# Arena layout of the expert phase: the order of the combine-weight buffer `gw` and the selection buffer `selg`

A Trainium2 kernel in raw Bass, reviewed for correctness before it was run.

## The reference

~~~python
import jax, jax.numpy as jnp
from jax import lax
import numpy as np
D_MODEL = 1024
BATCH = 1
SEQ = 256
DEPTH = 1
DEC_BATCH = 1
DEC_SEQ = 32
PAST_LEN = 128
CHUNK = 64
D_MIX = D_MODEL
HGRN_WIDTH = D_MIX // 2
HGRN_KDIM = 128
HGRN_HEADS = HGRN_WIDTH // HGRN_KDIM
HGRN_VDIM = HGRN_WIDTH // HGRN_HEADS
CONV_CH = D_MIX - HGRN_WIDTH
CONV_WIDTH = 31
IN_COLS = 4 * HGRN_WIDTH + 2 * CONV_CH
N_EXPERTS = 32
TOP_K = 4
D_FF = D_MODEL
SWIGLU_LIMIT = 7.0
SWIGLU_ALPHA = 1.702
PLE_DIM = 256
MOE_BLOCK = 128
EPS = 1e-6
kernel_name = 'hybrid_hgrn2_conformer_moe_stream_step'
def _rmsnorm(x, g):
    x32 = x.astype(jnp.float32)
    y = x32 * lax.rsqrt(jnp.mean(x32 * x32, axis=-1, keepdims=True) + EPS)
    return y.astype(x.dtype) * g
def _layernorm(x, g, b):
    x32 = x.astype(jnp.float32)
    mu = jnp.mean(x32, axis=-1, keepdims=True)
    var = jnp.mean(jnp.square(x32 - mu), axis=-1, keepdims=True)
    return ((x32 - mu) * lax.rsqrt(var + EPS)).astype(x.dtype) * g + b
def _hgrn2_scan(q, logf, k, v, s0, chunk):
    bsz, t, h, _ = q.shape
    dv = v.shape[-1]
    n = t // chunk
    def to_chunks(a):
        return a.reshape(bsz, n, chunk, h, a.shape[-1]).transpose(1, 0, 3, 2, 4)
    causal = jnp.tril(jnp.ones((chunk, chunk), dtype=bool))[:, :, None]
    def step(s, xs):
        qc, gc, kc, vc = xs
        b = jnp.cumsum(gc, axis=2)
        decay = jnp.exp(jnp.where(causal, b[:, :, :, None, :] - b[:, :, None, :, :], -jnp.inf))
        scores = jnp.einsum('bhtk,bhsk,bhtsk->bhts', qc, kc, decay)
        o = jnp.einsum('bhts,bhsv->bhtv', scores, vc) + jnp.einsum('bhtk,bhkv->bhtv', qc * jnp.exp(b), s)
        b_last = b[:, :, -1:, :]
        s_new = jnp.exp(b_last[:, :, 0, :])[..., None] * s + jnp.einsum('bhsk,bhsv->bhkv', kc * jnp.exp(b_last - b), vc)
        return s_new, o
    s_fin, o = lax.scan(step, s0, (to_chunks(q), to_chunks(logf), to_chunks(k), to_chunks(v)))
    return o.transpose(1, 0, 3, 2, 4).reshape(bsz, t, h, dv), s_fin
def _moe(x2d, w_router, b_router, w_gate_up, b_gate_up, w_down, b_down):
    n_tok, d = x2d.shape
    logits = (x2d @ w_router + b_router).astype(jnp.float32)
    top_val, top_idx = lax.top_k(logits, TOP_K)
    gates = jax.nn.softmax(top_val, axis=-1).astype(x2d.dtype)
    n_assign = n_tok * TOP_K
    flat_e = top_idx.reshape(n_assign)
    order = jnp.argsort(flat_e)
    sorted_e = flat_e[order]
    tok = order // TOP_K
    counts = jnp.bincount(flat_e, length=N_EXPERTS)
    padded = ((counts + MOE_BLOCK - 1) // MOE_BLOCK) * MOE_BLOCK
    pad_end = jnp.cumsum(padded)
    pad_start = pad_end - padded
    grp_start = jnp.cumsum(counts) - counts
    dest = pad_start[sorted_e] + (jnp.arange(n_assign) - grp_start[sorted_e])
    n_blocks = -(-n_assign // MOE_BLOCK) + N_EXPERTS
    rows = n_blocks * MOE_BLOCK
    xs = jnp.zeros((rows, d), x2d.dtype).at[dest].set(x2d[tok])
    block_e = jnp.minimum(jnp.searchsorted(pad_end, jnp.arange(n_blocks) * MOE_BLOCK, side='right'), N_EXPERTS - 1)
    def expert_block(args):
        xb, e = args
        gu = xb @ w_gate_up[e] + b_gate_up[e]
        gate = jnp.minimum(gu[:, :D_FF], SWIGLU_LIMIT)
        up = jnp.clip(gu[:, D_FF:], -SWIGLU_LIMIT, SWIGLU_LIMIT)
        hid = (up + 1.0) * (gate * jax.nn.sigmoid(SWIGLU_ALPHA * gate))
        return hid @ w_down[e] + b_down[e]
    ys = lax.map(expert_block, (xs.reshape(n_blocks, MOE_BLOCK, d), block_e)).reshape(rows, d)
    w_sorted = gates.reshape(n_assign)[order]
    return jnp.zeros_like(x2d).at[tok].add(w_sorted[:, None] * ys[dest])
def _layer(x, pe, s0, conv_buf, chunk, lb, norm_mix, w_in, hgrn_norm, conv_w, conv_b, conv_ln_g, conv_ln_b,
           w_out, norm_ffn, w_router, b_router, w_gate_up, b_gate_up, w_down, b_down, w_ple, norm_ple, w_ple_gate):
    bsz, t, _ = x.shape
    h = _rmsnorm(x, norm_mix)
    proj = h @ w_in
    q, fz, inp, g, u_a, u_b = jnp.split(
        proj, [HGRN_WIDTH, 2 * HGRN_WIDTH, 3 * HGRN_WIDTH, 4 * HGRN_WIDTH, 4 * HGRN_WIDTH + CONV_CH], axis=-1)
    def heads(a):
        return a.astype(jnp.float32).reshape(bsz, t, HGRN_HEADS, -1)
    lb_h = lb.reshape(HGRN_HEADS, HGRN_KDIM)
    f = lb_h + (1.0 - lb_h) * jax.nn.sigmoid(heads(fz))
    o, s_new = _hgrn2_scan(heads(q), jnp.log(f), 1.0 - f, heads(inp), s0.astype(jnp.float32), chunk)
    o = _rmsnorm(o, hgrn_norm.reshape(HGRN_HEADS, HGRN_VDIM).astype(jnp.float32))
    o = o.reshape(bsz, t, HGRN_WIDTH).astype(x.dtype) * jax.nn.silu(g)
    u = u_a * jax.nn.sigmoid(u_b)
    upad = jnp.concatenate([conv_buf.astype(u.dtype), u], axis=1)
    c = lax.conv_general_dilated(upad, conv_w[:, None, :], window_strides=(1,), padding='VALID',
                                 dimension_numbers=('NWC', 'WIO', 'NWC'), feature_group_count=CONV_CH) + conv_b
    new_buf = upad[:, -(CONV_WIDTH - 1):]
    c = jax.nn.silu(_layernorm(c, conv_ln_g, conv_ln_b))
    x = x + jnp.concatenate([o, c], axis=-1) @ w_out
    x = x + _moe(_rmsnorm(x, norm_ffn).reshape(bsz * t, D_MODEL), w_router, b_router,
                 w_gate_up, b_gate_up, w_down, b_down).reshape(bsz, t, D_MODEL)
    x = x + jax.nn.sigmoid(_rmsnorm(x, norm_ple) @ w_ple_gate) * (pe @ w_ple)
    return x, s_new.astype(x.dtype), new_buf
def setup_inputs(seed: int = 0) -> dict:
    key = jax.random.key(seed)
    ks = jax.random.split(key, 32)
    f32 = jnp.float32
    def nrm(k, shape, scale):
        return jax.random.normal(k, shape, f32) * scale
    def gain(k, shape):
        return 1.0 + nrm(k, shape, 0.05)
    return {
        'x_prompt': nrm(ks[0], (BATCH, SEQ, D_MODEL), 1.0),
        'x_sample': nrm(ks[1], (DEC_BATCH, DEC_SEQ, D_MODEL), 1.0),
        'state_hgrn': nrm(ks[2], (DEPTH, DEC_BATCH, HGRN_HEADS, HGRN_KDIM, HGRN_VDIM), 0.5),
        'cache_conv': nrm(ks[3], (DEPTH, DEC_BATCH, CONV_WIDTH - 1, CONV_CH), 0.5),
        'p_prompt': nrm(ks[4], (DEPTH, BATCH, SEQ, PLE_DIM), 1.0),
        'p_sample': nrm(ks[5], (DEPTH, DEC_BATCH, DEC_SEQ, PLE_DIM), 1.0),
        'norm_mix': gain(ks[6], (DEPTH, D_MODEL)),
        'w_in': nrm(ks[7], (DEPTH, D_MODEL, IN_COLS), D_MODEL ** -0.5),
        'hgrn_lb_logits': nrm(ks[8], (DEPTH + 1, HGRN_WIDTH), 0.5),
        'hgrn_norm': gain(ks[9], (DEPTH, HGRN_WIDTH)),
        'conv_w': nrm(ks[10], (DEPTH, CONV_WIDTH, CONV_CH), CONV_WIDTH ** -0.5),
        'conv_b': nrm(ks[11], (DEPTH, CONV_CH), 0.01),
        'conv_ln_g': gain(ks[12], (DEPTH, CONV_CH)),
        'conv_ln_b': nrm(ks[13], (DEPTH, CONV_CH), 0.01),
        'w_out': nrm(ks[14], (DEPTH, D_MIX, D_MODEL), D_MIX ** -0.5),
        'norm_ffn': gain(ks[15], (DEPTH, D_MODEL)),
        'w_router': nrm(ks[16], (DEPTH, D_MODEL, N_EXPERTS), D_MODEL ** -0.5),
        'b_router': nrm(ks[17], (DEPTH, N_EXPERTS), 0.01),
        'w_gate_up': nrm(ks[18], (DEPTH, N_EXPERTS, D_MODEL, 2 * D_FF), D_MODEL ** -0.5),
        'b_gate_up': nrm(ks[19], (DEPTH, N_EXPERTS, 2 * D_FF), 0.01),
        'w_down': nrm(ks[20], (DEPTH, N_EXPERTS, D_FF, D_MODEL), D_FF ** -0.5),
        'b_down': nrm(ks[21], (DEPTH, N_EXPERTS, D_MODEL), 0.01),
        'w_ple': nrm(ks[22], (DEPTH, PLE_DIM, D_MODEL), PLE_DIM ** -0.5),
        'norm_ple': gain(ks[23], (DEPTH, D_MODEL)),
        'w_ple_gate': nrm(ks[24], (DEPTH, D_MODEL, D_MODEL), D_MODEL ** -0.5),
        'norm_final': gain(ks[25], (D_MODEL,)),
    }
def reference(x_prompt, x_sample, state_hgrn, cache_conv, p_prompt, p_sample, norm_mix, w_in, hgrn_lb_logits,
              hgrn_norm, conv_w, conv_b, conv_ln_g, conv_ln_b, w_out, norm_ffn, w_router, b_router, w_gate_up,
              b_gate_up, w_down, b_down, w_ple, norm_ple, w_ple_gate, norm_final):
    lb_all = jnp.cumsum(jax.nn.softmax(hgrn_lb_logits.astype(jnp.float32), axis=0), axis=0)
    bp = x_prompt.shape[0]
    s0_prompt = jnp.zeros((bp, HGRN_HEADS, HGRN_KDIM, HGRN_VDIM), jnp.float32)
    buf0_prompt = jnp.zeros((bp, CONV_WIDTH - 1, CONV_CH), x_prompt.dtype)
    sample_len = x_sample.shape[1]
    yp, ys = x_prompt, x_sample
    sp_list, cp_list, ss_list, cs_list = [], [], [], []
    for l in range(DEPTH):
        params = (norm_mix[l], w_in[l], hgrn_norm[l], conv_w[l], conv_b[l], conv_ln_g[l], conv_ln_b[l], w_out[l],
                  norm_ffn[l], w_router[l], b_router[l], w_gate_up[l], b_gate_up[l], w_down[l], b_down[l],
                  w_ple[l], norm_ple[l], w_ple_gate[l])
        yp, sp, cp = _layer(yp, p_prompt[l], s0_prompt, buf0_prompt, CHUNK, lb_all[l], *params)
        ys, ss, cs = _layer(ys, p_sample[l], state_hgrn[l], cache_conv[l], sample_len, lb_all[l], *params)
        sp_list.append(sp)
        cp_list.append(cp)
        ss_list.append(ss)
        cs_list.append(cs)
    y_prompt = _rmsnorm(yp, norm_final)
    y_sample = _rmsnorm(ys, norm_final)
    return (y_prompt, y_sample, jnp.stack(sp_list), jnp.stack(cp_list), jnp.stack(ss_list), jnp.stack(cs_list))
_drawn_inputs = setup_inputs
def setup_inputs(seed=0):
    import zlib
    import numpy as np
    out = dict(_drawn_inputs(seed))
    spreads = {}
    factors = {'b_gate_up': 8.0, 'b_down': 8.0, 'norm_ple': 7.537}
    for name, (base, spread) in spreads.items():
        noise = np.random.default_rng([zlib.crc32(name.encode()), seed]).standard_normal(out[name].shape)
        drawn = base * np.exp(spread * noise) if base else spread * noise
        out[name] = __import__('jax').numpy.asarray(drawn.astype(out[name].dtype))
    for name, factor in factors.items():
        out[name] = (out[name] * factor).astype(out[name].dtype)
    return out
~~~

## The kernel before

This version failed with a data race:

~~~text
RaceCondition: Single-core race (core 0)
WRITE(arena) without proper synchronization with prior op READ(arena) which is PE instruction #622, but this WRITE is only synchronized with PE instructions through #610.
Prior Instruction I-1070 :  PE Matmult out=[dt.float32@ps_set+1536:[[4096, 128], [1, 288]]] in=[dt.float32@arena_set+8106:[[15248, 128], [1, 288]], dt.float32@cst_set+256:[[738, 128], [1, 128]]] start_tensor_calc=False stop_tensor_calc=True tile_size=(128, 128) tile_position=(0, 0)  update:S[mean_mm]++1
Current Instruction I-2802 : DVE Memset wait:S[out_done]>=64 out=[dt.float32@arena_set+496112:[[15248, 32], [1, 288]]] mode=Const constant=0 
~~~

Parts that the change does not touch are left out, as marked.

~~~python
from contextlib import ExitStack
import numpy as np
import concourse.bass as bass
from concourse import mybir
ALU = mybir.AluOpType
ACT = mybir.ActivationFunctionType
F32 = mybir.dt.float32
BF16 = mybir.dt.bfloat16
I32 = mybir.dt.int32
U32 = mybir.dt.uint32
AX = mybir.AxisListType.X
P = 128
D = 1024
DC = D // P
NB = 3
SEQ, DEC = 256, 32
T = SEQ + DEC
ROWS = [P, P, DEC]
H, KD = 4, 128
W = H * KD
CW = 31
PAD = CW - 1
UP = PAD + SEQ + PAD + DEC
CV = UP - PAD
CH = 32
NCH = T // CH
HALVES = [16, 8, 4, 2, 1]
NLEV = len(HALVES) + 1
E = 32
TOPK = 4
SLOTS = 64
PAIRS = E // 2
OVER = 4
LIST = 24
MORE = SEQ * TOPK // SLOTS + DEC * TOPK // SLOTS
RING = 6
UNIT = 4096
LEAD = 9
PER = 12
EARLY = 5
FREE = 5
SMALL = 1080
EPS = 1e-6
LIMIT, ALPHA = 7.0, 1.702
TINY = 2.0 ** -64
C_ID, C_TRI, C_ONE, C_IOTA, C_MASK, C_EYE, C_OVER = 0, 128, 256, 384, 448, 640, 674
C_END = C_OVER + OVER * PAIRS
R_MIX, R_FFN, R_PLE, R_LB, R_CB, R_LG, R_LBI, R_HN, R_END = 0, 8, 16, 24, 32, 36, 40, 44, 48
R_XG = R_END + CW * H
def constants():
    c = np.zeros((P, C_END), np.float32)
    c[:, C_ID:C_ID + P] = np.eye(P)
    c[:, C_TRI:C_TRI + P] = np.triu(np.ones((P, P)), 1)
    c[:, C_ONE:C_ONE + P] = 1.0
    c[:, C_IOTA:C_IOTA + SLOTS] = np.arange(SLOTS)
    s = np.arange(P)[:, None] % CH
    t = np.arange(CH)[None, :]
    masks = [(s == t)]
    for m in HALVES:
        masks.append((s // (2 * m) == t // (2 * m)) & (s % (2 * m) < m) & (t % (2 * m) >= m))
    c[:, C_MASK:C_MASK + NLEV * CH] = np.concatenate(masks, 1)
    c[:96, C_EYE:C_EYE + E] = np.arange(96)[:, None] % E == np.arange(E)[None, :]
    c[:, C_OVER:] = OVER * PAIRS - np.arange(OVER * PAIRS)
    return c
class Own:
    def __init__(self, engine, semaphore):
        self.engine, self.semaphore, self.count = engine, semaphore, 0
    def inc(self, ins):
        ins.then_inc(self.semaphore, 1)
        self.count += 1
        return self.count
    def link(self, ins):
        self.engine.wait_ge(self.semaphore, self.inc(ins))
def convolve(V, own, chunks, taps, U, out, par, done, ready):
    for w in taps:
        for cc in chunks:
            tap = par[:, R_END + w * H + cc:R_END + w * H + cc + 1]
            if w:
                own.engine.wait_ge(own.semaphore, done[cc])
            if w == 0:
                ins = V.tensor_scalar(out[:, cc, :], U[:, cc, 0:CV], tap, par[:, R_CB + cc:R_CB + cc + 1],
                                      ALU.mult, ALU.add)
            elif w < CW - 1:
                ins = V.scalar_tensor_tensor(out=out[:, cc, :], in0=U[:, cc, w:w + CV], scalar=tap,
                                             in1=out[:, cc, :], op0=ALU.mult, op1=ALU.add)
            else:
                V.scalar_tensor_tensor(out=out[:, cc, 0:SEQ], in0=U[:, cc, w:w + SEQ], scalar=tap,
                                       in1=out[:, cc, 0:SEQ], op0=ALU.mult, op1=ALU.add)
                ins = V.scalar_tensor_tensor(out=out[:, cc, SEQ:T], in0=U[:, cc, w + CV - DEC:w + CV],
                                             scalar=tap, in1=out[:, cc, CV - DEC:CV], op0=ALU.mult, op1=ALU.add)
            if w < CW - 1:
                done[cc] = own.inc(ins)
            else:
                ins.then_inc(ready, 1)
def program(nc, a, o):
    with ExitStack() as ctx:
        def sb(name, cols, dt=F32):
            return ctx.enter_context(nc.sbuf_tensor(name, [P, cols], dt))
        def sem(name):
            return ctx.enter_context(nc.semaphore(name))
        ps = ctx.enter_context(nc.psum_tensor("ps", [P, 8, 512], F32))
        ring = sb("ring", RING * UNIT)
        cst = sb("cst", C_END)
        par = sb("par", R_XG + DC)
        acc = sb("acc", NB * D)
        ple = sb("ple", NB * D)
        xs = sb("xs", 2 * 3 * D // 2)
        sam = sb("sam", D // 2)
        bias = sb("bias", D)
        small = sb("small", SMALL)
        tbl = sb("tbl", 32, I32)
        pT = sb("pT", 2 * T)
        def cs(at, n, rows=P):
            return cst[0:rows, at:at + n]
        ident, tri, ones = cs(C_ID, P), cs(C_TRI, P), cs(C_ONE, P)
        used = [0]
        def sm(n):
            used[0] += n
            assert used[0] <= SMALL, used[0]
            return small[:, used[0] - n:used[0]]
        def blocks(x, b=NB):
            return x.rearrange("p (b n) -> p b n", b=b)
        lbt, oml, lb_m, lb_e = sm(H), sm(H), sm(H), sm(2 * H)
        dec = blocks(sm(H * NCH), H)
        ss, rstd, rs4, brow = sm(NB), sm(NB), sm(1), sm(E)
        hss, hrs = sm(NB * H), sm(NB * H)
        lg, top, topf = blocks(sm(NB * E)), blocks(sm(NB * 8)), blocks(sm(NB * 8))
        topi = blocks(sm(NB * 8).bitcast(U32))
        wts, wsum, ntop = blocks(sm(NB * TOPK)), sm(NB), sm(NB)
        msk4 = sm(4 * E)
        msk, gat, htmp = blocks(msk4[:, 0:NB * E]), blocks(sm(NB * E)), blocks(sm(NB * E))
        posm = blocks(sm(NB * (E + 2)))
        cnt, pmax, over = sm(E), sm(PAIRS), sm(OVER * PAIRS)
        lst, lblk, lcode = sm(LIST), sm(LIST), sm(LIST)
        cur, curg, curw = blocks(sm(NB * 2)), blocks(sm(NB * 2)), blocks(sm(NB * 2))
        ARENA = 15248
        arena = sb("arena", ARENA)
        at = [0]
        def ar(n):
            at[0] += n
            assert at[0] <= ARENA, at[0]
            return arena[:, at[0] - n:at[0]]
        hT = ar(DC * T).rearrange("p (c t) -> p c t", c=DC)
        mixT = hT
        qf, kf, cf = ar(H * T), ar(H * T), ar(H * T)
        U_flat = ar(H * UP)
        U = blocks(U_flat, H)
        cacc = blocks(ar(H * CV), H)
        Qd, Kd = ar(H * T), ar(H * T)
        KdT_flat = ar(NB * W)
        KdT = blocks(KdT_flat)
        St = [ar(W), ar(W)]
        So = ar(W)
        lev = ar(H * T)
        tails = Kd[0:PAD, 0:2 * W]
        par_rows = cacc[:, 0, 0:2 * P]
        gain_rows = cacc[0:4, 1, 0:2 * P]
        crow = Kd[0:PAD, 0:W]
        A_Q = DC * T
        A_CONV = A_Q + 3 * H * T + H * UP
        A_QD = A_CONV + H * CV
        A_ST = A_QD + 2 * H * T + NB * W
        junk1 = arena[:, A_QD:A_QD + D]
        reset = KdT_flat[:, 0:H * T]
        csq = blocks(U_flat[:, 0:H * T], H)
        Ss = sam[:, 0:W]
        sel = blocks(sam[:, 0:NB * P])
        ubs = KdT_flat[:, 0:H * T]
        xn = blocks(ple[:, :])
        v, g = blocks(ple[:, 0:NB * W]), blocks(ple[:, NB * W:2 * NB * W])
        ple3, X2 = blocks(ple[:, :]), blocks(acc[:, :])
        lq, lk = xs[:, 0:H * T], xs[:, H * T:2 * H * T]
        og = blocks(arena[:, A_Q:A_Q + NB * W])
        osq = blocks(arena[:, A_Q + NB * W:A_Q + 2 * NB * W])
        pr = blocks(xs[:, 2 * H * T:2 * H * T + NB * 256])
        score = xs[:, 2 * H * T:2 * H * T + NB * H * CH].rearrange("p (b h t) -> p b h t", b=NB, h=H)
        stmp = xs[:, 2 * H * T + NB * H * CH:3072].rearrange("p (b h t) -> p b h t", b=NB, h=H)
        croot = xs[:, 2016:2016 + T]
        xn2 = blocks(xs[:, 0:NB * D])
        junk2 = arena[:, A_CONV:A_CONV + D]
        wr = arena[:, A_QD:A_QD + DC * E]
        braw = xs[0:96, 0:2 * D]
        bres = arena[0:96, A_ST:A_ST + D]
        def h4(x):
            return blocks(x, H)
        at2 = [A_CONV]
        def ex(n):
            at2[0] += n
            assert at2[0] <= ARENA, at2[0]
            return arena[:, at2[0] - n:at2[0]]
        xT = blocks(ex(D), DC)
        gw = ex(T)
        selg = blocks(ex(NB * P))
        oneh = ex(P // 2).bitcast(BF16)
        ex(D - T - NB * P - P // 2)
        gbuf, sgm, ubuf = ex(D), ex(D), ex(D)
        xdec = pT[:, 0:2 * P]
        hidT = blocks(ex(D), DC)
        ybuf = ex(D)
        eye = cst[:, C_EYE:C_EYE + E + 2]
        gate0 = blocks(arena[:, 0:DC * W], DC)
        h3T = blocks(arena[:, A_CONV:A_CONV + DC * T], DC)
        sg = blocks(arena[:, A_CONV + DC * T:A_CONV + DC * T + NB * D])
        gate1 = blocks(arena[:, DC * W:DC * W + EARLY * W], EARLY)
        junk3, nfin = xs[:, 0:D], xs[:, D:2 * D]
        biasb = bias[:, :].bitcast(BF16)
        def pcol(at, n):
            return par[:, at:at + n]
        def by_token(at, n, t):
            return par[:, at:at + n].unsqueeze(2).broadcast_to([P, n, t])
        S = {n: sem(n) for n in (
            "cst_in", "x_in0", "x_in1", "x_in2", "par_in", "w_in_head", "aux_in", "p_in", "raw_in",
            "gate_in", "wr_in", "bd_in", "nfin_in",
            "dve", "pool", "act",
            "par_mm", "lb_sub", "sq", "nvar", "nsqrt", "xn_ready", "xt_mm", "ht_ready", "pt_mm", "pt_ready",
            "proj_mm", "ubsig_ready", "u_ready", "f_sig", "q_ready", "v_ready", "gsig_ready", "g_ready",
            "f_ready", "lnf_ready", "c_ready", "ec_ready", "ed_ready", "edx_ready", "qd_ready", "kd_ready",
            "lev_neg", "lev_exp", "lev_q", "lev_k", "lev_mm", "lev_done", "kdt_mm", "kdt_ready",
            "um_mm", "st_ready", "o_mm", "osq_ready", "gated", "hvar", "hsqrt", "mixa_ready", "mixa_mm", "mixa_copied",
            "conv_ready", "mean_mm", "csq_ready", "var_mm", "cvar",
            "csqrt", "cn_ready", "csig_ready", "mixc_ready", "tail_mm", "tail_ready",
            "out_mm", "x2_ready", "pl_mm", "xn2_ready", "xt2_mm", "lg_mm", "top_ready",
            "wexp", "msk_ready", "gat_ready", "pos_mm", "table_ready", "gT_mm", "wr_ready", "x2_lo", "x2_hi", "bias_ready", "zero_ready",
            "gw_zero",
            "unit_done", "oneh_ready", "sel_cur", "sel_ready", "selg_cur", "selg_ready",
            "gath_mm", "xt_ev", "gate_ready", "sig_ready", "up_ready", "gs_ready", "hid_ready", "hidt_mm",
            "hidt_ev", "y_ev", "gw_mm", "gw_ev", "comb_mm", "comb_add",
            "rs4_ready", "x3t_mm", "h3_ready", "pg_mm", "pg_sig", "x4_ready", "y_ready0", "y_ready1", "y_ready2",
            "y_scaled", "last_rstd", "out_done")}
        S["pl_ready"] = [sem(f"pl_ready{i}") for i in range(6)]
        full = [sem(f"ring_full{i}") for i in range(RING)]
        def slot(u):
            return ring[:, (u % RING) * UNIT:(u % RING + 1) * UNIT]
        block = ctx.enter_context(nc.Block())
        outs = {n: o[i] for i, n in enumerate(("yp", "ys", "sp", "cp", "ss", "cs"))}
        GROUPS = [1, 0, 5, 4, 2, 3]
        PROJ_DONE = [4, 8, 12, 16, 19, 22]
        O_BANK = (6, 7, 0)
        T3_BANK = (6, 7, 0, 1, 2, 3)
        PG_BANK = (4, 5, 6, 7, 0, 1)
        PL_BANK = (3, 4, 3, 4, 7, 6)
        X_BANK = ((1, 2), (5, 6), (7, 0))
        ROW_OF = [(a["x_prompt"], 0), (a["x_prompt"], P), (a["x_sample"], 0)]
        @block.sync
        def _(sp):
            for b in range(NB):
                src, r = ROW_OF[b]
                sp.dma_start(X2[0:ROWS[b], b, :], src[0, r:r + ROWS[b], :]).then_inc(S[f"x_in{b}"], 16)
            sp.dma_start(cst[:, :], a["consts"]).then_inc(S["cst_in"], 16)
            at_row = 0
            rows = par_rows[:, 0:P]
            for name, n in (("norm_mix", 8), ("norm_ffn", 8), ("norm_ple", 8), ("hgrn_lb_logits", 8),
                            ("conv_b", 4), ("conv_ln_g", 4), ("conv_ln_b", 4), ("hgrn_norm", 4)):
                sp.dma_start(rows[at_row:at_row + n, :],
                             a[name].rearrange("l (c p) -> (l c) p", p=P)).then_inc(S["par_in"], 16)
                at_row += n
            sp.dma_start(gain_rows, a["norm_ffn"].rearrange("l (k n) -> (l k) n", n=2 * P)).then_inc(S["par_in"], 16)
            sp.dma_start(par_rows[0:CW * H, P:2 * P],
                         a["conv_w"].rearrange("l w (c p) -> (l w c) p", p=P)).then_inc(S["par_in"], 16)
            def w_in(u, lo, hi, done):
                sp.dma_start(slot(u).rearrange("p (c n) -> p c n", c=DC)[:, :, lo:hi],
                             a["w_in"][0, :, GROUPS[u] * W + lo:GROUPS[u] * W + hi].rearrange(
                                 "(c p) n -> p c n", p=P)).then_inc(done, 16)
            w_in(0, 0, W // 2, S["w_in_head"])
            for r in range(3):
                sp.dma_start(braw[r * E:(r + 1) * E, :], a["b_gate_up"][0]).then_inc(S["raw_in"], 16)
            w_in(0, W // 2, W, full[0])
            for u in range(1, 6):
                w_in(u, 0, W, full[u])
            for n in range(2):
                u = 6 + n
                sp.wait_ge(S["proj_mm"], PROJ_DONE[u - RING])
                sp.dma_start(slot(u).rearrange("p (c n) -> p c n", c=DC),
                             a["w_out"][0, :, n * W:(n + 1) * W].rearrange("(c p) n -> p c n", p=P)
                             ).then_inc(full[u % RING], 16)
            sp.wait_ge(S["proj_mm"], PROJ_DONE[2])
            sp.dma_start(slot(8)[:, 0:2 * D].rearrange("p (c n) -> p c n", c=2),
                         a["w_ple"][0].rearrange("(c p) n -> p c n", p=P)).then_inc(full[8 % RING], 16)
            def expert_unit(j, pair2, k):
                if k < 8:
                    e, r = k // 4, k % 4 * 2 * P
                    src = a["w_gate_up"][0, bass.ds(pair2 + e, 1), r:r + 2 * P, :].rearrange(
                        "o (p c) n -> p (o c n)", c=2)
                else:
                    e, r = (k - 8) // 2, k % 2 * 4 * P
                    src = a["w_down"][0, bass.ds(pair2 + e, 1), r:r + 4 * P, :].rearrange(
                        "o (p c) n -> p (o c n)", c=4)
                sp.dma_start(slot(LEAD + k), src).then_inc(full[(LEAD + k) % RING], 16)
            before = {0: ("proj_mm", PROJ_DONE[3]), 1: ("proj_mm", PROJ_DONE[4]), 2: ("proj_mm", PROJ_DONE[5]),
                      3: ("out_mm", 6), 4: ("out_mm", 6), 5: ("pl_mm", 6)}
            for k in range(PER):
                if k in before:
                    sp.wait_ge(S[before[k][0]], before[k][1])
                else:
                    sp.wait_ge(S["unit_done"], k - RING + 1)
                expert_unit(0, 0, k)
            with sp.Fori(1, PAIRS) as j:
                for k in range(PER):
                    sp.wait_ge(S["unit_done"], j * PER + (k - RING + 1))
                    expert_unit(j, j * 2, k)
            sp.wait_ge(S["table_ready"], 1)
            n_more = sp.value_load(tbl[0:1, 0:1], min_val=0, max_val=MORE)
            with sp.If(n_more > 0):
                with sp.Fori(0, n_more) as i:
                    pair2 = sp.value_load(tbl[0:1, bass.ds(i + 1, 1)], min_val=0, max_val=E - 2)
                    for k in range(PER):
                        sp.wait_ge(S["unit_done"], i * PER + (PAIRS * PER + k - RING + 1))
                        expert_unit(i + PAIRS, pair2, k)
            steps = n_more + PAIRS
            sp.wait_ge(S["unit_done"], steps * PER + (1 - RING))
            sp.dma_start(slot(LEAD)[:, 0:(DC - EARLY) * W].rearrange("p (c n) -> p c n", n=W),
                         a["w_ple_gate"][0, EARLY * P:D, W:2 * W].rearrange("(c p) n -> p c n", p=P)
                         ).then_inc(full[LEAD % RING], 16)
            sp.wait_ge(S["gath_mm"], steps * 2 + 2)
            sp.dma_start(nfin, a["norm_final"].rearrange("(o n) -> o n", o=1).broadcast_to([P, D])
                         ).then_inc(S["nfin_in"], 16)
            for b in range(NB):
                sp.wait_ge(S[f"y_ready{b}"], 1)
                dst = outs["yp"][0, b * P:(b + 1) * P, :] if b < 2 else outs["ys"][0]
                sp.dma_start(dst, sg[0:ROWS[b], b, :]).then_inc(S["out_done"], 16)
            sp.wait_ge(S["out_done"], 16 * 7)
        @block.tensor
        def _(pe):
            mm, tr = nc.tensor.matmul, nc.tensor.transpose
            pe.wait_ge(S["cst_in"], 16)
            pe.wait_ge(S["par_in"], 16 * 10)
            tr(ps[:, 0, 0:R_END], par_rows[0:R_END, 0:P], cs(C_ID, R_END, R_END))
            tr(ps[:, 0, 64:64 + CW * H], par_rows[0:CW * H, P:2 * P],
               cs(C_ID, CW * H, CW * H))
            for r in range(2):
                t = tr(ps[:, 0, 256 + r:256 + DC:2], gain_rows[:, r:2 * P:2], cs(C_ID, 4, 4))
            t.then_inc(S["par_mm"], 1)
            for b in range(NB):
                n = ROWS[b]
                pe.wait_ge(S["xn_ready"], b + 1)
                for c in range(DC):
                    t = tr(ps[:, 2 + 2 * b + c // 4, (c % 4) * n:(c % 4 + 1) * n],
                           xn[0:n, b, c * P:(c + 1) * P], cs(C_ID, n, n))
                    if c % 4 == 3:
                        t.then_inc(S["xt_mm"], 1)
            def turn_frames():
                pe.wait_ge(S["p_in"], 16 * NB)
                for c in range(2):
                    for b in range(NB):
                        tr(ps[:, 1 + c, b * P:b * P + ROWS[b]], pr[0:ROWS[b], b, c * P:(c + 1) * P],
                           cs(C_ID, ROWS[b], ROWS[b]))
                pe.wait_ge(S["aux_in"], 16 * 3)
                for cc in range(H):
                    t = tr(ps[:, 2, T + cc * PAD:T + (cc + 1) * PAD], crow[:, cc * P:(cc + 1) * P],
                           cs(C_ID, PAD, PAD))
                t.then_inc(S["pt_mm"], 1)
            ROUND = (0, 3, 4, 5, 6, 7)
            reader = [(S["f_sig"], n + 1) for n in range(4)] + [(S["q_ready"], n + 1) for n in range(4)] + \
                     [(S["ubsig_ready"], n + 1) for n in range(4)] + [(S["u_ready"], n + 1) for n in range(4)]
            def free_bank(t):
                if t >= 6:
                    pe.wait_ge(*reader[t - 6])
                return ROUND[t % 6]
            def columns(u, part=range(4)):
                w = slot(u).rearrange("p (c n) -> p c n", c=DC)
                for cc in part:
                    if u == 0 and cc == 0:
                        pe.wait_ge(S["w_in_head"], 16)
                    elif cc == (2 if u == 0 else 0):
                        pe.wait_ge(full[u], 16)
                    bank = free_bank(4 * u + cc)
                    for k in range(DC):
                        t = mm(ps[:, bank, 0:T], w[:, k, cc * P:(cc + 1) * P], hT[:, k, :],
                               start=(k == 0), stop=(k == DC - 1))
                    t.then_inc(S["proj_mm"], 1)
            def row_block(src, w, b, bank, ks, last, w_from=0):
                for k in ks:
                    if b < 2:
                        t = mm(ps[:, bank, :], src[:, k, b * P:(b + 1) * P], w[:, k - w_from, :],
                               start=(k == 0), stop=(k == last), skip_group_check=True)
                    else:
                        for q in range(4):
                            t = mm(ps[q * DEC:(q + 1) * DEC, bank, 0:P], src[:, k, SEQ:T],
                                   w[:, k - w_from, q * P:(q + 1) * P], start=(k == 0), stop=(k == last),
                                   tile_position=(0, q * DEC), skip_group_check=True)
                return t
            def level(l):
                lqs, lks = (qf, kf) if l == 0 else (lq, lk)
                if l:
                    pe.wait_ge(S["lev_q"], l)
                    pe.wait_ge(S["lev_k"], l)
                else:
                    pe.wait_ge(S["kd_ready"], 1)
                    pe.wait_ge(S["q_ready"], 4)
                if l >= 2:
                    pe.wait_ge(S["lev_done"], l - 1)
                out = ps[:, 1 + l % 2, 0:NB * H * CH].rearrange("p (b h t) -> p b h t", b=NB, h=H)
                for i in range(NCH):
# ... lines 394 to 511 left out
            TB = ((3, 4), (1, 2), (5, 6))
# ... lines 513 to 556 left out
            G, PP, QQ = 0, 4, 6
# ... lines 558 to 594 left out
            def step(j):
# ... lines 596 to 653 left out
                for b in range(NB):
                    t = tr(ps[:, QQ + 1, b * P:b * P + ROWS[b]], selg[0:ROWS[b], b, :],
                           cs(C_ID, ROWS[b], ROWS[b]))
                t.then_inc(S["gw_mm"], 1)
# ... lines 658 to 706 left out
        def _(act):
# ... lines 708 to 735 left out
            ROUND = (0, 3, 4, 5, 6, 7)
# ... lines 737 to 937 left out
        def _(dve):
            V = nc.vector
# ... lines 940 to 966 left out
            link(V.tensor_tensor(lb_m, pcol(R_LB, H), pcol(R_LB + H, H), ALU.max))
            V.tensor_tensor(blocks(lb_e, 2), blocks(pcol(R_LB, 2 * H), 2),
                            lb_m.unsqueeze(1).broadcast_to([P, 2, H]), ALU.subtract).then_inc(S["lb_sub"], 1)
            def columns_with_gain(dst, b, done, ready, banks, gain):
# ... lines 971 to 1217 left out
            link(V.tensor_copy(topf, topi))
            chosen = selg.rearrange("p b (k e) -> p b k e", k=TOPK)
            link(V.tensor_tensor(chosen, cs(C_IOTA, E).unsqueeze(1).unsqueeze(1).broadcast_to([P, NB, TOPK, E]),
                                 topf[:, :, 0:TOPK].unsqueeze(3).broadcast_to([P, NB, TOPK, E]), ALU.is_equal))
# ... lines 1222 to 1237 left out
            FIRST = 0
# ... lines 1239 to 1249 left out
            def weigh(j, pair2, offset):
                place(curg, pair2, offset)
                V.tensor_copy(curw, columns_of(pair2, gat)).then_inc(S["selg_cur"], 1)
                dve.wait_ge(S["selg_cur"], j * 2 + 1)
                sel = selg.rearrange("p b (e s) -> p (b e) s", e=2)
                V.tensor_tensor(sel, iota_s, per_slot(curg), ALU.is_equal).then_inc(S["selg_cur"], 1)
                dve.wait_ge(S["selg_cur"], j * 2 + 2)
# ... lines 1257 to 1403 left out
INS = ["x_prompt", "x_sample", "state_hgrn", "cache_conv", "p_prompt", "p_sample", "norm_mix", "w_in",
# ... lines 1405 to 1407 left out
OUTS = [(1, SEQ, D), (1, DEC, D), (1, 1, H, KD, KD), (1, 1, PAD, W), (1, 1, H, KD, KD), (1, 1, PAD, W)]
def kernel(**inputs):
# ... lines 1410 to 1415 left out
    for name, x in given.items():
        arrays[f"in_{name}"] = x
        aps[name] = nc.dram_tensor(f"in_{name}", x.shape, mybir.dt.from_np(x.dtype), kind="ExternalInput").ap()
    for i, shape in enumerate(OUTS):
        outs.append(nc.dram_tensor(f"out_{i}", shape, F32, kind="ExternalOutput").ap())
# ... lines 1421 to 1424 left out
~~~

## The change

The kernel reuses one SBUF arena for the mixer phase and then for the expert phase. The combine weights `gw` are partly zeroed early on the vector engine, while the convolution norm still reads its accumulator `cacc`. Allocating `selg` before `gw` moves `gw` past the end of `cacc`, onto columns of `Qd` that the output matmuls have finished with. `selg` is first written after routing, so it can take the columns that `cacc` holds until later.

~~~diff
--- before.py
+++ after.py
@@ -188,10 +188,10 @@
             at2[0] += n
             assert at2[0] <= ARENA, at2[0]
             return arena[:, at2[0] - n:at2[0]]
         xT = blocks(ex(D), DC)
+        selg = blocks(ex(NB * P))
         gw = ex(T)
-        selg = blocks(ex(NB * P))
         oneh = ex(P // 2).bitcast(BF16)
         ex(D - T - NB * P - P // 2)
         gbuf, sgm, ubuf = ex(D), ex(D), ex(D)
         xdec = pT[:, 0:2 * P]
~~~

## The check

The check is the build for the chip, then a run in the instruction-level simulator with its race detector on. The run must end, and the outputs must be finite and agree with the reference within bounds. The ways it can end:

A. it passes
B. a data race: two accesses to the same memory (SBUF, PSUM or DRAM) that nothing orders, a PSUM bank conflict among them
C. a semaphore race: a wait that different increments can meet, or an increment or clear that is not ordered with a wait and can change what the wait sees
D. deadlock or hang: instructions wait on each other for ever, whether the build finds the cycle, the simulator stops, or the run times out
E. NaN or inf turns up in an output or on the way
F. wrong values: finite, but they differ from the reference by more than the check allows
G. a read of memory that was never written or still holds another tile's data, or an access out of bounds
H. the build refuses the kernel: no space, an operand or instruction that the hardware rules do not allow, or a check of the builder such as low-precision accumulation
I. the chip stops the program with an error

## The review, before the run

**Addresses.** `A_CONV` = 2304 + 3456 + 1392 = 7152, `A_QD` = 7152 + 4·318 = 8424 and `A_ST` = 12264. `xT` takes 7152–8176.

- Before: `gw` 8176–8464, `selg` 8464–8848.
- After: `selg` 8176–8560, `gw` 8560–8848.
- `oneh` stays at 8848, and the padding and all later buffers keep their places. The sizes still sum to `D`, so no assertion can fire.

**The reported race.** The PE read at 8106 for 288 columns is `cacc[:, 3, 0:T]`, ending at 8394. The DVE memset at partition 32, column 8176, is the old `gw`. The new `gw` starts 136 columns past the end of `cacc`, so this pair is gone.

**`Qd` under the new `gw`.** `Qd` spans 8424–9576. Its last PE readers should be the `o_mm` matmuls. Counting PE instructions from the visible loops puts these before about #600, and the memset is ordered with PE through #610. This looks safe, though the `o_mm` code is hidden.

**`junk1`.** It covers 8424–9448 and looks like scratch for the first norm. Later dependencies should cover it.

**`selg` in its new place.** `chosen = selg.rearrange(...)` is written after top-k. By then DVE has waited for the logits, which follow every use of `cacc` and `wr`. Inside the steps, `weigh`, the PE transposes and `gw_mm` use the same semaphores as before. This is safe.

**Final phase.** `h3T` covers 7152–9456, so it contained both buffers before and still does. Their order inside it should not matter.

**`wr`, the place that deserves the least trust.** `wr = arena[:, A_QD:A_QD + DC * E]` is 8424–8680 on all 128 partitions. The new `gw` overlaps it on 8560–8680. That is 120 columns, reaching from row chunk 4 to chunk 7 of the router weights. The old `gw` overlapped only 8424–8464, so the swap triples the shared area.

The memset must run before the router. DVE must later wait on `out_mm` to form X2, which would order it well past PE #622. The failure report shows it ordered only through #610. So at the memset, `wr` is not yet read by `lg_mm`, and one of three things holds:

- The `wr` DMA (`wr_in`) or its scaling (`wr_ready`) overlaps the memset with no wait between them, which is a race. The memset's visible wait is `out_done >= 64`. That counts the state and cache output DMAs, not `wr_in`.
- `wr` is complete and ordered before the memset. Zeros then replace router weights on the memset partitions, and routing is wrong.
- `wr` is loaded later and ordered after the memset. Rows of `gw` meant to be zero then hold weights for tokens 0–119. This is harmless only if the matching rows of `ybuf` are zero.

Placing `wr` at `A_QD`, past `cacc`, suggests a prefetch as soon as `Qd` is dead while `cacc` is still live. That is the same window as the memset. The `wr` DMA is not in the sync program, which is shown whole, so another queue issues it. No visible line ties that queue to `gw_zero` or ties DVE to `wr_in`. The earlier report does not clear this overlap, because it names only one conflicting access.

The 288 padding columns at 8912–9200 are exactly `T` wide and clear both `cacc` and `wr`. `gw` was not put there.

**Other classes.** No semaphore count or wait changes, so a new deadlock or semaphore race is unlikely. All shapes and dtypes stay the same. Column 8560 is fp32-aligned, and the bitcast `oneh` does not move. The region was written earlier as `Qd`, so an unwritten read is unlikely. Numerics change only if the `wr` overlap does damage.

Chances: A 0.19, B 0.63, C 0.01, D 0.02, E 0.01, F 0.12, G 0.01, H 0.01, I 0.00.

Forecast: B

## The result

The version failed with a data race.

~~~text
RaceCondition: Single-core race (core 0)
WRITE(arena) without proper synchronization with prior op WRITE(arena) which is DVE instruction #269, but this WRITE is only synchronized with DVE instructions through #267.
Prior Instruction I-2800 : DVE TensorTensor wait:S[wr_in]>=16 out=[dt.float32@arena_set+8424:[[15248, 128], [1, 256]]] in=[dt.float32@arena_set+8424:[[15248, 128], [1, 256]], dt.float32@par_set+8:[[180, 128], [1, 8], [0, 32]]] op=AluOpType.mult  update:S[wr_ready]++1
Current Instruction I-2802 : DVE Memset wait:S[out_done]>=64 out=[dt.float32@arena_set+496496:[[15248, 32], [1, 288]]] mode=Const constant=0 
~~~

## The repair

A later version passed the same check. Against the failing version:

~~~diff
--- before.py
+++ after.py
@@ -184,21 +184,22 @@
         def h4(x):
             return blocks(x, H)
         at2 = [A_CONV]
         def ex(n):
             at2[0] += n
             assert at2[0] <= ARENA, at2[0]
             return arena[:, at2[0] - n:at2[0]]
         xT = blocks(ex(D), DC)
         selg = blocks(ex(NB * P))
+        oneh = ex(P // 2).bitcast(BF16)
+        ex(64)
         gw = ex(T)
-        oneh = ex(P // 2).bitcast(BF16)
-        ex(D - T - NB * P - P // 2)
+        ex(D - 64 - T - NB * P - P // 2)
         gbuf, sgm, ubuf = ex(D), ex(D), ex(D)
         xdec = pT[:, 0:2 * P]
         hidT = blocks(ex(D), DC)
         ybuf = ex(D)
         eye = cst[:, C_EYE:C_EYE + E + 2]
         gate0 = blocks(arena[:, 0:DC * W], DC)
         h3T = blocks(arena[:, A_CONV:A_CONV + DC * T], DC)
         sg = blocks(arena[:, A_CONV + DC * T:A_CONV + DC * T + NB * D])
         gate1 = blocks(arena[:, DC * W:DC * W + EARLY * W], EARLY)
~~~

## Why

**What collides.** `wr = arena[:, A_QD:A_QD + DC * E]` occupies columns 8424–8680 on all 128 partitions. After the change `gw = ex(T)` occupies 8560–8848.

An arena row holds 15248 elements. The memset's offset is therefore 496496 = 32 · 15248 + 8560: partitions 32–63, columns 8560–8848, which is part of `gw`. The prior instruction writes `[1, 256]` from 8424 on 128 partitions, which is `wr`. The two share columns 8560–8680, 120 columns on 32 partitions.

**Order of events.** I-2800 runs on DVE. It waits for `wr_in`, multiplies `wr` in place by eight parameter columns at offset 8 (`R_FFN`), and raises `wr_ready`. I-2802, also on DVE, zeroes part of `gw`. Its printed wait is `out_done` at 64 or more. The tool counts it as ordered with DVE only through #267, and the scaling is #269. Nothing on DVE waits for the scaling to finish before the memset, so the two writes to shared columns are unordered.

**A wait alone would not cure it.** The memset follows the scaling in program order. Ordered behind it, the memset would leave zeros in the router weights: experts 8–31 of row chunk 4 and all of chunks 5 to 7, on partitions 32–63. If `lg_mm` reads `wr` after that, routing is wrong (not run). The position of `lg_mm` is in lines left out. The first report leaves the memset unordered with PE #622, and the logits need the layer output, which comes after the convolution norm.

**The earlier version.** With `gw` at 8176–8464, the memset already covered 8424–8464 of `wr`, 40 columns. The instruction carries the same number, I-2802, in both reports. The first report named one conflict, with the `cacc` read. Swapping `selg` and `gw` removed that one and widened the overlap with `wr` from 40 columns to 120.

**The repair.** `selg` stays at 8176–8560.

- `oneh`, 64 columns, moves in front of `gw` to 8560–8624.
- `ex(64)` skips 8624–8688.
- `gw` then starts at 8688 and ends at 8976, 8 columns past the end of `wr` and well past `cacc`, which ends at 8424.

Both of the first two lines are needed. With `oneh` alone, `gw` would start at 8624 and still share 56 columns with `wr`. The last line, with `- 64` in the padding, makes the five pieces after `xT` sum to `D` again, so `gbuf` stays at 9200. It does not itself remove the race.

This is a cure, because the early-zeroed buffer no longer shares a byte with live router weights. `oneh` and `selg` now lie over `wr` or `cacc`. The passing run shows their writes are ordered after the old readers, though the ordering code is left out. It also shows no conflict for `gw` over the old `Qd` columns.

**Not settled.** What I-2801 is, which four DMAs make up the 64 in `out_done`, and what values the failing layout would have produced.

## On a chip

By the code, harm is likely: if the memset lands last, router weights are zeroed before the logits read them. The Trainium skill's page "VectorE: DVE Perf Modes" says the drain between vector instructions is no data-visibility fence, but its measurements are of reads after writes, so which of two overlapping writes survives is not shown. That `lg_mm` reads `wr` after the memset is inferred, since that code is left out.

## The review in hindsight

The forecast was right and named the buffer. The deciding step was computing `wr` as 8424–8680 against the new `gw` at 8560, "120 columns", and placing the memset before the router.

One emphasis was off. The review leaned on the load: "No visible line ties that queue to `gw_zero` or ties DVE to `wr_in`." The run shows DVE does wait for `wr_in`, at the scaling. The unordered pair is the scaling and the memset, both on DVE. The review did name the scaling in its first bullet, but did not say that two vector instructions with overlapping outputs need a wait, as `Own.link` in the printed code provides for dependent ones, or an explicit drain between them.

It listed the race and the zeroed weights as alternatives, which they are as outcomes of one run. They are also two sides of one overlap, since ordering the memset after the scaling would expose the second.

The remark that the 288 padding columns clear both buffers points to another place for `gw`, clear of `cacc` and `wr` by the arithmetic (not run). The passing repair solved it differently, by putting `gw` at 8688.

## What to carry to other kernels

When a buffer is moved to escape one reported overlap, list every view that is live at the time of its earliest write and compare column ranges with all of them; the race report here named one conflict while an overlap with a second view already existed. Check pairs on the same engine too: the race detector here reported two vector instructions that write the same bytes with nothing ordering them. Before adding a wait, ask whether the later write would destroy data still to be read; if so, a wait for the earlier write alone does not cure it, and separate addresses or a write after the last read are what to look at.
